# A change to a kernel

A Trainium2 kernel in Tile. Each change is traced through the code before it is run; then its result is given, and at the end why.

## The inputs

From the reference program:

~~~python
D_MODEL = 1024
BATCH = 1
SEQ = 256
DEPTH = 1
GRID_W = 64
CTX_LEN = 256
NORM_EPS = 1e-6
N_MOD = 6
NA_HEADS = 16
NA_HEAD_DIM = 64
NA_WIDTH = NA_HEADS * NA_HEAD_DIM
NA_KH = 8
NA_KW = 16
ROPE_BASE = 10000.0
SSD_WIDTH = 2 * D_MODEL
SSD_HEAD_DIM = 64
SSD_HEADS = SSD_WIDTH // SSD_HEAD_DIM
SSD_GROUPS = 4
SSD_STATE = 128
SSD_CONV = 5
SSD_CHUNK = 128
SSD_XBC = SSD_WIDTH + 2 * SSD_GROUPS * SSD_STATE
N_EXPERTS = 16
EXPERT_FF = 2048
EC_CAPACITY_FACTOR = 2
IN_COLS = 3 * NA_WIDTH + SSD_WIDTH + SSD_XBC + 2 * SSD_HEADS + 2 * D_MODEL
DEPTH_2 = 2
HEAD_DIM = 64
A_HEADS = 4
A_VDIM = 2 * HEAD_DIM
B_HEADS = 8
B_BRANCHES = ((128, 1), (512, 4), (2048, 16))
B_BLOCK = 128
C_HEADS = 16
C_Q_RANK = 384
C_KV_RANK = 256
C_NOPE = 64
C_ROPE = 32
C_VDIM = 64
C_SCALE = (C_NOPE + C_ROPE) ** -0.5
IDX_HEADS = 8
IDX_DIM = 64
IDX_ROPE = 32
TOPK_MAX = 256
Q_BLOCK = 128
D_FF = 4 * D_MODEL
PLE_DIM = 256
ROPE_THETA = 10000.0
EPS = 1e-6
N_EVEN = (DEPTH_2 + 1) // 2
F32 = jnp.float32
def setup_inputs(seed=0):
    out = dict(first_inputs(seed))
    for name, value in second_inputs(seed + 1).items():
        if name != "x":
            out[name + "_2"] = value
    return out
def setup_inputs(seed=0):
    import zlib
    import numpy as np
    out = dict(_drawn_inputs(seed))
    spreads = {}
    factors = {'norm_post_ffn': 3.268,
     'na_rpb': 7.136,
     'ssd_d_skip': 4.442,
     'g_cq_2': 2.743,
     'g_ckv_2': 5.435}
    for name, (base, spread) in spreads.items():
        noise = np.random.default_rng([zlib.crc32(name.encode()), seed]).standard_normal(out[name].shape)
        drawn = base * np.exp(spread * noise) if base else spread * noise
        out[name] = jnp.asarray(drawn.astype(out[name].dtype))
    for name, factor in factors.items():
        out[name] = (out[name] * factor).astype(out[name].dtype)
    return out
~~~

## The kernel

This version passes the check below. Parts that the changes do not touch are left out, as marked.

~~~python
import math
from contextlib import ExitStack
import numpy as np
import concourse.bass as bass
import concourse.tile as tile
from concourse import mybir
from concourse._compat import with_exitstack
F32 = mybir.dt.float32
F32R = mybir.dt.float32r
AF = mybir.ActivationFunctionType
OP = mybir.AluOpType
AX = mybir.AxisListType
PSUM = bass.MemoryType.PSUM
NEG = -1e30
class Streams:
    class Item:
        pass
    def __init__(self):
        self.now, self.live = 0.0, []
    def add(self, gen, rank):
        it = self.Item()
        it.gen, it.rank, it.wake, it.cond, it.done = gen, rank, self.now, None, False
        self.live.append(it)
        return it
# ... lines 25 to 47 left out
class Weights:
    class Piece:
        pass
    def __init__(self, nc, st, pool, raws, cuts, lat=3.5, pool_every=0):
        self.nc, self.st, self.pool, self.raws, self.cuts, self.lat = nc, st, pool, raws, cuts, lat
        self.blocks, self.order, self.loaded, self.cut, self.live = [], [], 0, 0, 0
        self.pool_every, self.raw_pool = pool_every, pool
    def plan(self, W, r0, kt, c0, n, uses=2, g=4, s=2, raw=False):
        parts = []
        for q in range(0, kt, g):
            k = min(g, kt - q)
            b = len(self.blocks)
            self.blocks.append([W[r0 + q * 128:r0 + (q + k) * 128, c0:c0 + n].rearrange("(k p) n -> p k n", p=128), k, n, None])
            for i in range(0, k, s):
                pc = self.Piece()
                pc.block, pc.s, pc.kk, pc.left, pc.hi, pc.raw = b, i, min(s, k - i), uses, None, raw
                pc.idx = len(self.order)
                self.order.append(pc)
                parts.append((q + i, pc.kk, pc))
        return parts
    def load(self):
        while self.loaded < min(self.order[self.cut].block + self.raws, len(self.blocks)):
            blk = self.blocks[self.loaded]
            raw = self.raw_pool.tile([128, 2048], F32, name=f"wraw{self.loaded}", tag="wraw", bufs=self.raws)
            blk[3] = raw[:, :blk[1] * blk[2]].rearrange("p (k n) -> p k n", k=blk[1])
            self.nc.sync.dma_start(blk[3], blk[0])
            self.loaded += 1
    def pump(self):
        nc = self.nc
        while self.cut < len(self.order) and self.live < self.cuts:
# ... lines 78 to 85 left out
            hi, lo = (self.pool.tile([128, 1024], F32R, name=f"w{p}{self.cut}", tag="w" + p, bufs=self.cuts) for p in "hl")
# ... lines 87 to 93 left out
            self.live += 1
    def get(self, pc):
        yield lambda: self.has(pc)
        if pc.ready > self.st.now:
            yield pc.ready - self.st.now
    def has(self, pc):
        self.pump()
        return pc.hi is not None
    def use(self, pc):
        pc.left -= 1
        if not pc.left and not pc.raw:
            self.live -= 1
            self.pump()
P = dict(swq=1, side=(1, 3), d1a=2, raws1=3, cuts1=4, d2a=25, dl=20, lowu=1, pe1=0, raws2=2, cuts2=3, ering=15, eringx=2, ekeep=1, raws=3, cuts=5, pe3=0, d4=16, d2=12, d1=4, depth=3,
# ... lines 108 to 110 left out
def tile_kernel(ctx: ExitStack, tc: tile.TileContext, A, out, dbg=None):
# ... lines 112 to 114 left out
    def nm(s):
        uid[0] += 1
        return f"{s}_{uid[0]}"
    def dump(key, ap, dst=None):
        if key in dbg:
            nc.gpsimd.dma_start(dbg[key] if dst is None else dst(dbg[key]), ap)
    def phase(name, es, side=None):
        return es.enter_context(tc.tile_pool(name=name, bufs=1, side=side, reuse_waits="tile"))
    cst = phase("cst", ctx)
    st = Streams()
    ready = set()
    cx = {}
    L = {}
    def has(*keys):
        return lambda: all(k in ready for k in keys)
    def psum_phase(es, **banks):
        cx["psum"] = es.enter_context(tc.tile_pool(name="psum", bufs=1, space=PSUM, reuse_waits="tile"))
        cx["banks"] = banks
    def heap_phase(name, es, side=None, **bufs):
        cx["heap"] = phase(name, es, side)
        cx["bufs"] = bufs
    def bank(tag, *shape):
        return cx["psum"].tile([128] + list(shape or (512,)), F32, name=nm(tag), tag=tag, bufs=cx["banks"][tag])
    def buf(kb, shape, dt=F32):
        return cx["heap"].tile([128] + list(shape), dt, name=nm(f"d{kb}"), tag=f"d{kb}", bufs=cx["bufs"][f"d{kb}"])
    def pair(kb, kt, n=128):
        return tuple(buf(kb, (kt, n), F32R) for _ in range(2))
    def low(shape, dt=F32):
        return cx["low"].tile([128] + list(shape), dt, name=nm("dl"), tag="dl", bufs=P["dl"])
    def low_pair():
        return tuple(low((4, 128), F32R) for _ in range(2))
    def tagged(tag, shape, bufs, dt=F32):
        return cx["heap"].tile([128] + list(shape), dt, name=nm(tag), tag=tag, bufs=bufs)
    def col(n=1, bufs=16):
        return cst.tile([128, n], F32, name=nm("col"), tag=f"col{n}", bufs=bufs)
    pin = tc.keep_in_program_order
    def late(*a):
        return pin(dma(*a))
    dma = nc.gpsimd.dma_start if P["swq"] else nc.scalar.dma_start
    tri = cst.tile([128, 6, 128], F32, name="tri")
    nc.scalar.dma_start(tri, A["tri"])
    ident, m_gt, m_lt, m_le, m_ge, ones = (tri[:, i, :] for i in range(6))
    nhalf = cst.tile([128, 1], F32, name="nhalf")
    nc.gpsimd.memset(nhalf, -0.5)
    eps1024 = cst.tile([128, 1], F32, name="eps1024")
    nc.gpsimd.memset(eps1024, 1024e-6)
    def mm(out, lhsT, rhs, start, stop, rate=1.7e-3):
        nc.tensor.matmul(out, lhsT, rhs, start=start, stop=stop)
        st.now += rate * rhs.free_size()
    def tr(out, in_):
        nc.tensor.transpose(out, in_, ident)
        st.now += 0.11
    def mm3(ps, ah, al, bh, bl, first, last):
        nc.tensor.matmul(ps, ah, bh, start=first, stop=False)
        nc.tensor.matmul(ps, ah, bl, start=False, stop=False)
        nc.tensor.matmul(ps, al, bh, start=False, stop=last)
        st.now += 3 * max(0.213, 0.422e-3 * bh.free_size())
    def put(hi, lo, src):
        nc.scalar.activation(hi, src, AF.Copy)
        nc.vector.tensor_tensor(lo, src, hi.bitcast(F32), op=OP.subtract)
    def pool_tt(out, a, b, op):
        nc.gpsimd.tensor_tensor(out, a, b, op=op)
    def silu(dst, x, tmp):
        nc.scalar.activation(tmp, x, AF.Tanh, scale=0.5)
        nc.vector.scalar_tensor_tensor(tmp, tmp, 1.0, x, op0=OP.add, op1=OP.mult)
        nc.vector.tensor_scalar(dst, tmp, 0.5, None, op0=OP.mult)
    def sq_sum(src, n, dst):
        nc.scalar.activation(cst.tile([128, 1024], F32, name=nm("junk"), tag="junk", bufs=1)[:, 0:n], src, AF.Square, accum_out=dst)
    def rstd(src, n):
        ss, t, r = col(), col(), col()
        sq_sum(src, n, ss)
        nc.vector.tensor_scalar(t, ss, 1.0 / n, 1e-6, op0=OP.mult, op1=OP.add)
        nc.gpsimd.tensor_tensor(r, t, nhalf, op=OP.pow)
        return r
    def rstd32(halves):
        ss, s, q = col(2), col(), col()
        for c, y in enumerate(halves):
            sq_sum(y, 512, ss[:, c:c + 1])
        yield 1.5
        nc.vector.scalar_tensor_tensor(s, ss[:, 0:1], ss[:, 1:2], eps1024, op0=OP.add, op1=OP.add)
        nc.gpsimd.tensor_tensor(q, s, nhalf, op=OP.pow)
        yield 0.6
        return q
    def resid(dst, halves, grow, tmp=None):
        q = yield from rstd32(halves)
        for c, y in enumerate(halves):
            cols = slice(c * 512, c * 512 + 512)
            d = tmp() if tmp else tagged("rt", (512,), 2)
            nc.vector.scalar_tensor_tensor(d, y, q, grow[:, cols], op0=OP.mult, op1=OP.mult)
            nc.vector.tensor_tensor(dst[:, cols], dst[:, cols], d, op=OP.add)
            yield 1.6
    def row(pool, src, n, name, **kw):
        t = pool.tile([128, n], F32, name=name, **kw)
        late(t, bass.AP(tensor=src.tensor, offset=src.offset, ap=[[0, 128], [1, n]]))
        return t
    def lin(sp, kt0, n, parts, ps, first=True, last=True, wait=None):
        wts = cx["wts"]
        for i, (q, kk, pc) in enumerate(parts):
            yield from wts.get(pc)
            if wait:
                yield has(*[wait(q + j) for j in range(kk)])
            for j in range(kk):
                mm3(ps[:, :n], sp[0][:, kt0 + q + j, :], sp[1][:, kt0 + q + j, :], pc.hi[:, j, :], pc.lo[:, j, :],
                    first and i + j == 0, last and i == len(parts) - 1 and j == kk - 1)
            wts.use(pc)
            yield 0
    def plan(W, r0, KT, c0, ncols, n=512, **kw):
        return [cx["wts"].plan(W, r0, KT, c0 + c, min(n, ncols - c), **kw) for c in range(0, ncols, n)]
    def several(gens, depth, key, rank):
        active = []
        for g in gens:
            yield lambda: sum(not a.done for a in active) < depth
            active.append(st.add(g, rank))
        yield lambda: all(a.done for a in active)
        ready.add(key)
    res = phase("res", ctx)
    x1 = [res.tile([128, 1024], F32, name=f"x1_{t}") for t in range(2)]
    early = ExitStack()
    cx["wts"] = Weights(nc, st, phase("w1", early), P["raws1"], P["cuts1"], pool_every=P["pe1"])
    cx["low"] = phase("low", early)
    psum_phase(early, L=4, tp=2, S=2)
    heap_phase("h1", early, d2=P["d2a"], d1=P["d1a"])
    pre = phase("pre", early)
    cx["wts"].raw_pool = phase("w1r", early)
    W = A["w_in"]
    XBC0, DT0, GATE0 = 5120, 8192, 8256
    def plan_T(c0, ncols):
        return plan(W, 0, 8, c0, ncols, 256, uses=1, g=8, s=4)
    def plan_nat(c0, ncols, uses):
        return plan(W, 0, 8, c0, ncols, uses=uses)
    def plan_ada(blk):
        L["ada", blk] = plan(A["w_ada"], 0, 8, blk * 512, 512, uses=1, g=4, s=4, raw=True)[0]
    for blk in (2, 0, 3, 1):
        plan_ada(blk)
    L["dt"] = plan_T(DT0, 128)
    L["B"] = plan_T(XBC0 + 2048, 512)
    L["C"] = plan_T(XBC0 + 2560, 512)
    def plan_xs(g):
        L["xs", g] = plan_T(XBC0 + g * 512, 512)
    def plan_z(g):
        L["z", g] = plan_nat(3072 + g * 512, 512, 1)[0]
        plan_ada(4 + 2 * g)
        plan_ada(5 + 2 * g)
    def plan_br(g):
        L["br", g] = plan(A["w_br_ssd"], g * 512, 4, 0, 1024, uses=1)
    ORDER = ["xs0", "xs1", "z0", "br0", "xs2", "z1", "br1", "xs3", "z2", "br2", "gate2", "z3", "br3"]
    for what in ORDER:
        if what == "gate2":
            L["gate2"] = plan_nat(GATE0 + 1024, 1024, 1)
        else:
            dict(xs=plan_xs, z=plan_z, br=plan_br)[what[:-1]](int(what[-1]))
    for hf in range(2):
        for i, x in enumerate("qkv"):
            L[x, hf] = plan_nat(i * 1024 + hf * 512, 512, 1)[0]
    L["gate1"] = plan_nat(GATE0, 1024, 2)
    for hf in range(2):
        L["br_na", hf] = plan(A["w_br_na"], hf * 512, 4, 0, 1024)
    L["w_out"] = plan(A["w_out"], 0, 8, 0, 1024)
    cc = pre.tile([128, 8, 2], F32, name="cc")
    nc.scalar.dma_start(cc, A["cc"])
    cz = pre.tile([128, 8, 32], F32, name="cz")
    nc.gpsimd.memset(cz, 0.0)
    silu(cz[:, :, 0:2], cc, pre.tile([128, 8, 2], F32, name="cct"))
    bada = res.tile([128, 48], F32, name="bada")
    nc.scalar.dma_start(bada, A["b_ada_cols"])
    mod = res.tile([128, 48, 2], F32, name="mod")
    gpre = res.tile([128, 2, 8], F32, name="gpre")
    nc.scalar.dma_start(gpre, A["n_pre_cols"])
    gs2, rrow = res.tile([128, 8], F32, name="gs2"), res.tile([128, 16], F32, name="rrow")
    wr, wrs = (cx["low"].tile([128, 8, 16], F32, name=x) for x in ("wr", "wrs"))
    nc.scalar.dma_start(wr, A["w_router"].rearrange("(k p) n -> p k n", p=128))
    aff = res.tile([128, 2, 16], F32, name="aff")
    rx = [res.tile([128, 1], F32, name=f"rx{t}") for t in range(2)]
    iota = res.tile([128, 32], F32, name="iota")
    nc.scalar.dma_start(iota, A["iota"])
    hT = tuple(pre.tile([128, 8, 512], F32R, name="hT" + x) for x in "hl")
    def ada(blk):
        ps = bank("L")
        for g, (_, _, pc) in enumerate(L["ada", blk]):
            yield from cx["wts"].get(pc)
            for j in range(4):
                mm(ps[32 * j:32 * j + 32, :], cz[:, 4 * g + j, :], pc.hi[:, j, :], g == 0, g == 1, 0.46e-3)
            cx["wts"].use(pc)
            yield 0
        def tail():
            arow = buf(2, (512,))
            nc.vector.tensor_copy(arow, ps)
            yield 1.2
            tp = bank("tp", 4, 128)
            for b in range(4):
                tr(tp[:, b, :], arow[:, b * 128:(b + 1) * 128])
            m = mod[:, 4 * blk:4 * blk + 4, :]
            nc.vector.tensor_reduce(m, tp.rearrange("p b (j i) -> p b i j", j=4)[:, :, 0:2, :], axis=AX.X, op=OP.add)
            nc.vector.tensor_tensor(m, m, bada[:, 4 * blk:4 * blk + 4, None].to_broadcast([128, 4, 2]), op=OP.add)
            yield 0.6
            ready.add(("mod", blk))
        st.add(tail(), 0)
    xh = []
    def load_x():
        for t in range(4):
            x = [buf(2, (512,)) for _ in range(2)]
            for c in range(2):
                nc.scalar.dma_start(x[c], A["x" if t < 2 else "ctx"][(t % 2) * 128:(t % 2 + 1) * 128, c * 512:(c + 1) * 512])
            q = yield from rstd32(x)
            for c in range(2):
                nc.vector.tensor_scalar(x[c], x[c], q, 32.0, op0=OP.mult, op1=OP.mult)
            xh.append(x)
        yield 1.0
        ready.add("xh")
    def make_h():
        gs1 = pre.tile([128, 8, 2], F32, name="gs1")
        yield has("xh")
        for hf in range(2):
            yield has(("mod", 2 + hf), ("mod", hf))
            ks = slice(4 * hf, 4 * hf + 4)
            nc.vector.scalar_tensor_tensor(gs1[:, ks, :], mod[:, 8 + 4 * hf:12 + 4 * hf, :], 1.0,
                                           gpre[:, 0, ks, None].to_broadcast([128, 4, 2]), op0=OP.add, op1=OP.mult)
            for kt in range(4 * hf, 4 * hf + 4):
                tp = bank("tp", 4, 128)
                for t in range(4):
                    tr(tp[:, t, :], xh[t][hf][:, (kt % 4) * 128:(kt % 4 + 1) * 128])
                hf_ = buf(2, (512,))
                tv = tp.rearrange("p t n -> p (t n)")
                nc.scalar.activation(hf_[:, 0:256], tv[:, 0:256], AF.Identity, scale=gs1[:, kt, 0:1], bias=mod[:, kt, 0:1])
                nc.vector.tensor_scalar(hf_[:, 256:512], tv[:, 256:512], gs1[:, kt, 1:2], mod[:, kt, 1:2],
                                        op0=OP.mult, op1=OP.add)
                put(hT[0][:, kt, :], hT[1][:, kt, :], hf_)
                dump("hT", hf_, lambda d: d[:, kt, :])
                yield 0.9
                ready.add(("h", kt))
    cw = pre.tile([128, 24, 6], F32, name="cw")
    nc.scalar.dma_start(cw, A["conv_cols"])
    dsk = row(pre, A["ssd_d_skip"][0], 32, "dsk")
    dtc = pre.tile([128, 2, 64], F32, name="dtc")
    nc.scalar.dma_start(dtc, A["dt_rows"])
    rp = pre.tile([128, 2, 4, 32], F32, name="rp")
    nc.scalar.dma_start(rp, A["rope2d"])
    dt = pre.tile([128, 4, 64], F32, name="dt")
    a = pre.tile([128, 4, 64], F32, name="a")
    ex = pre.tile([128, 12, 32], F32, name="ex")
    nc.vector.tensor_scalar(cw, cw, 0.5, None, op0=OP.mult)
    sel = pre.tile([128, 12], F32, name="sel")
    nc.scalar.dma_start(sel, A["sel"])
    identr = pre.tile([128, 128], F32R, name="identr")
    nc.scalar.activation(identr, ident, AF.Copy)
    never = pre.tile([128, 2, 128], F32R, name="never")
    nc.scalar.activation(never, tri[:, 1:3, :], AF.Copy, scale=NEG)
    R, V = [], []
    def lin_T(key, T, evac, wait=None):
        for c, parts in enumerate(L[key]):
            n = parts[0][2].hi.shape[2] if parts[0][2].hi is not None else (128 if key == "dt" else 256)
            for b in range(n // 128):
                ps = bank("L")
                for i, (q, kk, pc) in enumerate(parts):
                    yield from cx["wts"].get(pc)
                    for j in range(kk):
                        if wait:
                            yield has(wait(q + j))
                        cols = slice(b * 128, b * 128 + 128)
                        mm3(ps[:, :T], pc.hi[:, j, cols], pc.lo[:, j, cols], hT[0][:, q + j, :T], hT[1][:, q + j, :T],
                            i + j == 0, i == len(parts) - 1 and j == kk - 1)
                    if b == n // 128 - 1:
                        cx["wts"].use(pc)
                    yield 0
                st.add(evac(2 * c + b, ps), 0)
    def lin_nat(key, sp, toks, evac, chunks=None):
        for c, parts in enumerate(L[key] if chunks is None else [L[key]]):
            pss = [bank("L") for _ in toks]
            for i, (q, kk, pc) in enumerate(parts):
                yield from cx["wts"].get(pc)
                for ti, t in enumerate(toks):
                    for j in range(kk):
                        x = sp(t)
                        mm3(pss[ti], x[0][:, q + j, :], x[1][:, q + j, :], pc.hi[:, j, :], pc.lo[:, j, :],
                            i + j == 0, i == len(parts) - 1 and j == kk - 1)
                    if i == len(parts) - 1:
                        st.add(evac(ti, c, pss[ti]), 0)
                    yield 0
                cx["wts"].use(pc)
    def h_tok(t):
        return tuple(x[:, :, t * 128:(t + 1) * 128] for x in hT)
    def ev_dt(b, ps):
        dtT = buf(2, (512,))
        nc.scalar.activation(dtT, ps, AF.Copy)
        yield 1.2
        tp = bank("tp", 4, 128)
        for t in range(4):
# ... lines 402 to 408 left out
        expA = pre.tile([128, 64], F32, name="expA")
# ... lines 410 to 422 left out
        nc.vector.tensor_scalar(dtx, dtx, 0.0, None, op0=OP.max)
        nc.vector.scalar_tensor_tensor(dt, dtq, 2.0, dtx, op0=OP.mult, op1=OP.add)
        nc.vector.scalar_tensor_tensor(a, dt, -1.0, expA[:, None, :].to_broadcast([128, 4, 64]), op0=OP.mult, op1=OP.mult)
        dump("dt", dt)
        yield 3.0
        cs = bank("tp", 12, 32)
        F, Bw = slice(0, 32), slice(32, 64)
        jobs = [[(m_le, 0, F)], [(m_ge, 0, Bw)], [(m_le, 1, F)], [(m_ge, 1, Bw)], [(m_gt, 0, F)], [(m_lt, 1, Bw)],
                [(m_gt, 2, F), (ones, 3, F)], [(m_gt, 3, F)], [(m_lt, 2, Bw)], [(m_lt, 3, Bw), (ones, 2, Bw)],
                [(ones, 0, F)], [(ones, 1, Bw)]]
        for i, job in enumerate(jobs):
            for k, (m, t, hs) in enumerate(job):
                mm(cs[:, i, :], m, a[:, t, hs], k == 0, k == len(job) - 1, 7e-3)
        nc.scalar.activation(ex, cs, AF.Exp)
        yield 1.0
        for i, t, hs in ((4, 0, F), (5, 1, Bw), (6, 2, F), (7, 3, F), (8, 2, Bw), (9, 3, Bw)):
            nc.vector.tensor_tensor(ex[:, i, :], ex[:, i, :], dt[:, t, hs], op=OP.mult)
        tot = bank("tp", 4, 128)
        for i in range(4):
            c, d = divmod(i, 2)
            for j in range(4):
                mm(tot[32 * j:32 * j + 32, i, :], a[:, c, d * 32:(d + 1) * 32], (m_le, m_ge)[d], True, True, 0.6e-3)
        hi, lo = buf(2, (4, 128), F32R), buf(2, (4, 128), F32R)
        put(hi, lo, tot)
        V.append(low( (4, 128)))
        nc.gpsimd.memset(V[0][0:64], 1.0)
        yield 1.5
        for rows, x in ((slice(64, 96), hi), (slice(96, 128), lo)):
            nc.vector.tensor_scalar(V[0][rows], x[rows].bitcast(F32), -1.0, None, op0=OP.mult)
        for i in range(4):
            r = low((4, 128), F32R)
            for rows, x in ((slice(0, 32), hi), (slice(32, 64), lo)):
                nc.vector.tensor_tensor(r[rows], sel[rows, 0:4, None].to_broadcast([32, 4, 128]),
                                        x[rows, i, None, :].bitcast(F32).to_broadcast([32, 4, 128]), op=OP.mult)
# ... lines 457 to 460 left out
    def conv(ps, ch, T, dst=None):
# ... lines 462 to 483 left out
        yield P["lat_silu"]
        dst = acc[:, :T] if dst is None else dst
        nc.vector.scalar_tensor_tensor(dst, th[:, :T], 1.0, acc[:, :T], op0=OP.add, op1=OP.mult)
        yield 1.0
        return dst
    Bn = [low((512,)) for _ in range(4)]
    BT = [low((4, 128)) for _ in range(2)]
    CT = [low((4, 128)) for _ in range(2)]
    xs = {}
    def ev_tok(ch, b, ps, dst, extra=None):
        o = yield from conv(ps, ch, 512)
        if extra:
            extra(o)
        tp = bank("tp", 4, 128)
        for t in range(4):
            tr(tp[:, t, :], o[:, t * 128:(t + 1) * 128])
        for t in range(4):
            nc.scalar.activation(dst[t][:, b * 128:(b + 1) * 128], tp[:, t, :], AF.Copy)
        yield 1.0
    def ev_B(b, ps):
        def keep(o):
            for c in range(2):
                nc.gpsimd.tensor_copy(BT[c][:, b, :], o[:, c * 128:(c + 1) * 128])
        yield from ev_tok(16 + b, b, ps, Bn, keep)
        ready.add(("B", b))
    def ev_C(b, ps):
        o = yield from conv(ps, 20 + b, 256)
        for c in range(2):
            nc.gpsimd.tensor_copy(CT[c][:, b, :], o[:, c * 128:(c + 1) * 128])
        yield 0.8
        ready.add(("C", b))
    def h8(x):
        return x.rearrange("p (h d) -> p h d", h=8)
    def ssd(g):
        yield has("ex", ("B", g), ("C", g), *(("xs", g, b) for b in range(4)))
        x = xs[g]
        hs = slice(g * 8, g * 8 + 8)
        hsb = slice(32 + g * 8, 32 + g * 8 + 8)
        gn = slice(g * 128, (g + 1) * 128)
        def scaled(t, w, pool):
            o = buf(2, (512,))
            wb = w[:, :, None].to_broadcast([128, 8, 64])
            if pool:
                pool_tt(h8(o), h8(x[t]), wb, OP.mult)
            else:
                nc.vector.tensor_tensor(h8(o), h8(x[t]), wb, op=OP.mult)
            return o
        H = {}
# ... lines 532 to 547 left out
        def chunk(c):
# ... lines 549 to 560 left out
            for hf in range(2):
                E = []
# ... lines 563 to 594 left out
            nc.vector.tensor_tensor(y, y, yd.rearrange("p b n -> p (b n)"), op=OP.add)
            dump("ssd", y, lambda d: d[c, :, g * 512:(g + 1) * 512])
            ys[g, c] = y
            yield 0.8
            ready.add(("y", g, c))
        yield from several([chunk(c) for c in range(2)], P["sdepth"], ("ssd", g), 1)
    ys, uT = {}, {}
    def ev_z(g):
        def ev(ti, _, ps):
# ... lines 604 to 607 left out
            dma(ssn, A["ssd_norm"][0:1, g * 512:(g + 1) * 512].partition_broadcast(128))
            yield has(("y", g, ti))
            u = ys.pop((g, ti))
            nc.vector.scalar_tensor_tensor(u, sz, 0.5, u, op0=OP.mult, op1=OP.mult)
# ... lines 612 to 617 left out
            for b in range(4):
                tr(tp[:, b, :], u[:, b * 128:(b + 1) * 128])
            uT[g, ti] = low_pair() if P["lowu"] else pair(2, 4)
            put(*uT[g, ti], tp)
            yield 1.5
            ready.add(("uT", g, ti))
        return ev
    def ev_br(g):
        def ev(ti, c, ps):
            o = x1[ti][:, c * 512:(c + 1) * 512]
            if g == 0:
                nc.scalar.activation(o, ps, AF.Copy)
            else:
                nc.vector.tensor_tensor(o, o, ps, op=OP.add)
            ready.add(("um", g, ti, c))
            yield 0.1
        return ev
    sg2 = {}
    def ev_gate2(ti, c, ps):
        sg2[ti, c] = buf(2, (512,))
        nc.scalar.activation(sg2[ti, c], ps, AF.Tanh, scale=0.5)
        yield has(("um", 3, ti, c))
        o = x1[ti][:, c * 512:(c + 1) * 512]
        nc.vector.scalar_tensor_tensor(o, sg2[ti, c], 1.0, o, op0=OP.add, op1=OP.mult)
        if c:
            dump("ussd", x1[ti], lambda d: d[ti])
    qz, kT, vn, oT = {}, {}, {}, {}
    def rope2d(dst, ps, ti, base):
        v, d = (x.rearrange("p (h a f i) -> p h a f i", h=8, a=2, f=2) for x in (ps, dst))
        cos, sin = (rp[:, ti, b, :].rearrange("p (a i) -> p a i", a=2)[:, None].to_broadcast([128, 8, 2, 16])
                    for b in (base, base + 1))
        mv = buf(2, (512,)).rearrange("p (f h a i) -> p f h a i", f=2, h=8, a=2)
        for f in range(2):
            nc.vector.tensor_tensor(d[:, :, :, f, :], v[:, :, :, f, :], cos, op=OP.mult)
            nc.vector.tensor_tensor(mv[:, f], v[:, :, :, 1 - f, :], sin, op=OP.mult)
        nc.gpsimd.tensor_tensor(d[:, :, :, 0, :], d[:, :, :, 0, :], mv[:, 0], op=OP.subtract)
        nc.gpsimd.tensor_tensor(d[:, :, :, 1, :], d[:, :, :, 1, :], mv[:, 1], op=OP.add)
    def ev_qk(kind, hf):
        def ev(ti, _, ps):
            n = buf(2, (512,))
            if ti < 2:
                rope2d(n, ps, ti, 2 * kind)
                yield P["lat_rope"]
            else:
                nc.scalar.activation(n, ps, AF.Copy)
                yield 1.2
# ... lines 664 to 666 left out
            if kind:
                kT[hf, ti] = buf(2, (4, 128))
                nc.scalar.activation(kT[hf, ti], tp, AF.Copy)
            else:
                for s in range(2):
                    q = qz[hf, ti, s] = buf(2, (4, 128))
# ... lines 673 to 677 left out
    def ev_v(hf):
        def ev(ti, _, ps):
            vn[hf, ti] = buf(2, (512,))
            nc.scalar.activation(vn[hf, ti], ps, AF.Copy)
            yield 1.0
            ready.add(("v", hf, ti))
        return ev
    def na_pair(hf, pr, t):
        bt = [buf(2, (512,)) for _ in range(2)]
        for s in range(2):
            o = 128 - 128 * t
            dma(bt[s][:, 0:256], A["na_bias"][hf * 8 + 2 * pr + s][:, o:o + 256])
            nc.gpsimd.memset(bt[s][:, 256:512], 0.0)
        yield has(("q", hf, t), *((x, hf, b) for x in "kv" for b in range(4)))
        Ss, mx = [], col(8)
        for s in range(2):
            ps = bank("S")
            for b in range(4):
                mm(ps[:, b * 128:(b + 1) * 128], qz[hf, t, s][:, pr, :], kT[hf, b][:, pr, :], True, True)
            S = buf(2, (512,))
            nc.vector.tensor_tensor_reduce(out=S, in0=ps, in1=bt[s], op0=OP.add, op1=OP.max, scale=1.0,
                                           scalar=-3e38, accum_out=mx[:, s:s + 1])
            Ss.append(S)
            yield 0.5
        nc.vector.tensor_scalar(mx[:, 2:4], mx[:, 0:2], -1.0, None, op0=OP.mult)
        yield P["lat_sm"]
        for s in range(2):
            nc.scalar.activation(Ss[s], Ss[s], AF.Exp, bias=mx[:, 2 + s:3 + s], accum_out=mx[:, 4 + s:5 + s])
        yield P["lat_exp"] + 0.3
        nc.vector.reciprocal(mx[:, 6:8], mx[:, 4:6])
        for s in range(2):
            nc.vector.tensor_scalar(Ss[s], Ss[s], mx[:, 6 + s:7 + s], None, op0=OP.mult)
        yield P["lat_nrm"]
        pT = []
        for s in range(2):
            tp = bank("tp", 4, 128)
            for b in range(4):
                tr(tp[:, b, :], Ss[s][:, b * 128:(b + 1) * 128])
            p = buf(2, (4, 128))
            if s:
                nc.vector.tensor_copy(p, tp)
            else:
                nc.scalar.activation(p, tp, AF.Copy)
            pT.append(p)
        yield P["lat_tp"]
        po = bank("tp", 128)
        for b in range(4):
            for s in range(2):
                c0 = (2 * pr + s) * 64
                mm(po[s * 64:(s + 1) * 64, :], vn[hf, b][:, c0:c0 + 64], pT[s][:, b, :], b == 0, b == 3, 0.9e-3)
        put(oT[hf, t][0][:, pr, :], oT[hf, t][1][:, pr, :], po)
        yield 0.8
    def attend(hf):
        for t in range(2):
            oT[hf, t] = low_pair()
        yield from several([na_pair(hf, pr, t) for pr in range(4) for t in range(2)], P["ndepth"], ("na", hf), 1)
    def main():
        for blk in (2, 0, 3, 1):
            yield from ada(blk)
        if dbg.get("stop") == "h":
            return
        wait = lambda k: ("h", k)
        yield from lin_T("dt", 512, ev_dt, wait)
        yield from lin_T("B", 512, ev_B)
        yield from lin_T("C", 256, ev_C)
        st.add(ssds(), 1)
        for what in ORDER:
            if what == "gate2":
                yield from lin_nat("gate2", h_tok, [0, 1], ev_gate2)
                continue
            kind, g = what[:-1], int(what[-1])
            if kind == "xs":
                if g > 1:
                    yield has(("ssd", g - 2))
                xs[g] = [buf(2, (512,)) for _ in range(4)]
                def ev(b, ps, g=g):
                    yield from ev_tok(g * 4 + b, b, ps, xs[g])
                    ready.add(("xs", g, b))
                yield from lin_T(("xs", g), 512, ev)
            elif kind == "z":
                yield from lin_nat(("z", g), h_tok, [0, 1], ev_z(g), 1)
                yield from ada(4 + 2 * g)
                yield from ada(5 + 2 * g)
            else:
                yield has(("uT", g, 0), ("uT", g, 1))
                yield from lin_nat(("br", g), lambda t, g=g: uT[g, t], [0, 1], ev_br(g))
        if dbg.get("stop") == "ssd":
            return
        for hf in range(2):
            yield from lin_nat(("q", hf), h_tok, [0, 1], ev_qk(0, hf), 1)
            yield from lin_nat(("k", hf), h_tok, range(4), ev_qk(1, hf), 1)
            yield from lin_nat(("v", hf), h_tok, range(4), ev_v(hf), 1)
            if hf == 0:
                st.add(attend_all(), 1)
        st.add(router_rows(), 1.5)
        for t in range(2):
            st.add(merge(t), 2 + t)
    def ssds():
        for g in range(4):
            yield from ssd(g)
    def attend_all():
        for hf in range(2):
            yield from attend(hf)
    def merge(t):
# ... lines 782 to 788 left out
        for hf in range(2):
            yield has(("na", hf))
            for c in range(2):
                yield from lin(oT[hf, t], 0, 512, L["br_na", hf][c], acc[c], hf == 0, hf == 1)
        for c in range(2):
            o = x1[t][:, c * 512:(c + 1) * 512]
            nc.vector.scalar_tensor_tensor(sg[c], sg[c], 1.0, acc[c], op0=OP.add, op1=OP.mult)
            pool_tt(o, o, sg[c], OP.add)
        dump("umix", x1[t], lambda d: d[t])
        if dbg.get("stop") != "attn":
            yield from mix(t)
    grow1, xt = [], {}
    def mod_row(dst, chunk, tag, tmp):
        for hf in range(2):
            dg = tmp()
            for b in range(4):
                k = chunk * 8 + hf * 4 + b
                nc.vector.tensor_scalar(dg[:, b, :], ident, mod[:, k, 0:1], None, op0=OP.mult)
            pb = bank(tag)
            mm(pb, ones, dg.rearrange("p b n -> p (b n)"), True, True)
            nc.vector.tensor_tensor(dst[hf], dst[hf], pb, op=OP.mult)
    def router_rows():
        yield has(*[("mod", b) for b in range(12)])
        for t in range(2):
            for c in range(2):
# ... lines 814 to 822 left out
        nc.vector.tensor_tensor(wr, wr, gs2[:, :, None].to_broadcast([128, 8, 16]), op=OP.mult)
        mod_row(grow1, 2, "S", lambda: low((4, 128)))
        yield 0.5
        ps = bank("S", 16)
        for kt in range(8):
            mm(ps, ones, wrs[:, kt, :], kt == 0, kt == 7)
        nc.vector.tensor_copy(rrow, ps)
    def mix(t):
        sp = [low_pair() for _ in range(2)]
        for c in range(2):
            tp = bank("tp", 4, 128)
            for b in range(4):
                tr(tp[:, b, :], x1[t][:, (4 * c + b) * 128:(4 * c + b + 1) * 128])
            hi, lo = sp[c]
            nc.scalar.activation(hi, tp, AF.Copy, scale=0.5)
            nc.vector.scalar_tensor_tensor(lo, tp, 0.5, hi.bitcast(F32), op0=OP.mult, op1=OP.subtract)
        yield 1.5
        acc = [bank("L") for _ in range(2)]
# ... lines 841 to 850 left out
        for c in range(2):
            cols = slice(c * 512, c * 512 + 512)
            d = low((512,))
            nc.vector.scalar_tensor_tensor(d, acc[c], q, grow1[c], op0=OP.mult, op1=OP.mult)
            nc.vector.tensor_tensor(x1[t][:, cols], xt[t, c], d, op=OP.add)
        x1T = []
        for c in range(2):
# ... lines 858 to 862 left out
            if c:
                nc.vector.tensor_copy(x1T[c], tp)
            else:
                nc.scalar.activation(x1T[c], tp, AF.Copy)
        for c in range(2):
            sq_sum(x1[t][:, c * 512:c * 512 + 512], 512, ss2[:, c:c + 1])
        dump("x1", x1[t], lambda d: d[t])
        yield 0.8
        for kt in range(8):
# ... lines 872 to 890 left out
    early.close()
    if dbg.get("stop") in ("h", "ssd", "attn", "mix"):
        return
    def plan_mlp(i):
        for f in range(9):
            if f < 8:
                L["in", i, f] = plan(A["w_mlp_in"][i], 0, 8, f * 512, 512)[0]
            if f:
                L["out", i, f - 1] = plan(A["w_mlp_out"][i], (f - 1) * 512, 4, 0, 1024)
        L["gate", i] = plan(A["w_ple_gate"][i], 0, 8, 0, 1024)
# ... lines 901 to 918 left out
    def load_c(name, shape):
        t = pc.tile([128, *shape], F32, name="c_" + name)
        late(t, A[name])
        return t
    def gain_row(gain):
        g = pc.tile([128, 1024], F32, name=nm("g"), tag="g", bufs=2)
        late(g, bass.AP(tensor=gain.tensor, offset=gain.offset, ap=[[0, 128], [1, 1024]]))
        return g
    def ple_load(i):
        ppT[i] = [pc.tile([128, 2, 256], dt, name=nm("pp" + x), tag="pp" + x, bufs=1)
                  for x, dt in (("h", F32R), ("l", F32R), ("t", F32))]
        late(ppT[i][2], A["p_T"][i].rearrange("(k p) n -> p k n", p=128))
    def ple_split(i):
        put(*ppT[i])
    heap_phase("me", me, "right")
    NE, NX = P["ering"], P["eringx"]
    slots = []
# ... lines 936 to 939 left out
    def load_e(ap, k, n):
        i = cx["nload"]
        cx["nload"] += 1
        s = i if i < NE + NX else (i - NX - NE) % NE
        t = slots[s][0].tile([128, k, n], F32, name=nm("ew"), tag="ew")
        nc.sync.dma_start(t if k > 1 else t[:, 0, :], ap)
        return t
    def drop_slots(n):
        while len(slots) > n:
            slots.pop()[1].close()
    xg = cx["heap"].tile([128, 8, 512], F32, name="xg")
    oh = cx["heap"].tile([128, 2, 16, 32], F32, name="oh")
# ... lines 952 to 961 left out
    tp = bank("tp", 2, 128)
    for t in range(2):
        tr(tp[0:16, t, :], aff[:, t, :])
    work, sel_, code = (rp_.tile([128, 256], F32, name=x)[0:16] for x in ("tkw", "tksel", "code"))
    m8 = rp_.tile([128, 8], F32, name="m8")[0:16]
    src = tp[0:16].rearrange("p t n -> p (t n)")
    for _ in range(4):
# ... lines 969 to 974 left out
    tp = bank("tp", 2, 16)
    for t in range(2):
        nc.tensor.transpose(tp[:, t, :], code[:, t * 128:(t + 1) * 128], ident[0:16, 0:16])
    codeT = rp_.tile([128, 2, 16], F32, name="codeT")
    nc.vector.tensor_copy(codeT, tp)
    ohr = rp_.tile([128, 2, 16, 32], F32R, name="ohr")
# ... lines 981 to 985 left out
    def load_ed(e, kc):
        return load_e(A["w_ed"][e, kc * 256:(kc + 1) * 256, :].rearrange("(k p) n -> p k n", p=128), 2, 1024)
    def gather(kt):
        ps = bank("tp")
        for i in range(4):
            t, p = divmod(i, 2)
            nc.tensor.matmul(ps, xcut[t, kt // 4][p][:, kt % 4 * 128:kt % 4 * 128 + 128], ohr[:, t].rearrange("p e s -> p (e s)"),
                             start=i == 0, stop=i == 3)
        if kt % 2:
            nc.vector.tensor_scalar(xg[:, kt, :], ps, gs2[:, kt:kt + 1], mod[:, 24 + kt, 0:1], op0=OP.mult, op1=OP.add)
        else:
            nc.scalar.activation(xg[:, kt, :], ps, AF.Identity, scale=gs2[:, kt:kt + 1], bias=mod[:, 24 + kt, 0:1])
    for kt in range(2):
        gather(kt)
    for e in range(16):
# ... lines 1001 to 1022 left out
        if e == 5:
            lam = pc.tile([128, 8], F32, name="lam")
# ... lines 1025 to 1041 left out
        tp = bank("tp", 4, 128)
# ... lines 1043 to 1052 left out
        G = tagged("G", (2, 128), 2)
# ... lines 1054 to 1126 left out
        ps = bank("S", 2, 256)
# ... lines 1128 to 1135 left out
        tp = bank("tp", 2, t + 1, 128)
# ... lines 1137 to 1149 left out
    def ple_proj(t, i):
        pe[i, t] = buf(4, (1024,))
        sp = tuple(x[:, :, t * 128:(t + 1) * 128] for x in ppT[i])
        for c in range(2):
            ps = bank("S")
            yield from lin(sp, 0, 512, L["ple", i][c], ps)
            nc.vector.tensor_copy(pe[i, t][:, c * 512:(c + 1) * 512], ps)
    def out_proj(t, sp, groups, gain, key):
        acc = [bank("X") for _ in range(2)]
        if key not in gains:
            gains[key] = gain_row(gain)
            nc.gpsimd.tensor_scalar(gains[key], gains[key], 32.0, None, op0=OP.mult)
        for g, (k, kt0, pcs) in enumerate(groups):
            yield has(k)
            for c in range(2):
                yield from lin(sp, kt0, 512, pcs[c], acc[c], g == 0, g == len(groups) - 1)
        yield from resid(h[t], acc, gains[key])
        dump(key, h[t], lambda d: d[t])
    def relu_T(t, ps, r, key):
        m = buf(2, (512,))
        nc.scalar.activation(m, ps, AF.Relu, scale=r)
# ... lines 1171 to 1173 left out
        tp = bank("tp", 4, 128)
# ... lines 1175 to 1221 left out
    def zero_q():
        q = buf(4, (4, 2, 128))
        for s in range(2):
            nc.gpsimd.memset(q[(1 - s) * 64:(2 - s) * 64, :, s, :], 0.0)
        return q
# ... lines 1227 to 1239 left out
        tp = bank("tp", 4, 128)
# ... lines 1241 to 1250 left out
    def rope2(dst, src, nh, half, cos, sin):
        cb, sb = (x[:, None, :].to_broadcast([128, nh, half]) for x in (cos, sin))
        a_, b_ = src[:, :, 0:half], src[:, :, half:2 * half]
        mv = buf(2, (512,))[:, :2 * nh * half].rearrange("p (f h i) -> p f h i", f=2, h=nh)
        nc.vector.tensor_tensor(mv[:, 0], b_, sb, op=OP.mult)
        nc.vector.tensor_tensor(mv[:, 1], a_, sb, op=OP.mult)
        nc.vector.tensor_tensor(dst[:, :, 0:half], a_, cb, op=OP.mult)
        nc.vector.tensor_tensor(dst[:, :, half:2 * half], b_, cb, op=OP.mult)
        nc.gpsimd.tensor_tensor(dst[:, :, 0:half], dst[:, :, 0:half], mv[:, 0], op=OP.subtract)
        nc.gpsimd.tensor_tensor(dst[:, :, half:2 * half], dst[:, :, half:2 * half], mv[:, 1], op=OP.add)
# ... lines 1261 to 1263 left out
        ps = bank("S", 2, 256)
# ... lines 1265 to 1274 left out
        tp = bank("tp", t + 1, 128)
# ... lines 1276 to 1287 left out
    def mixer_ab(t):
        hn, r = yield from pre_T(t, 0)
        rpr = bp.tile([128, 4, 32], F32, name=nm("rpr"), tag="rpr", bufs=2)
# ... lines 1291 to 1305 left out
        def diff():
            yield from several([diff_head(t, hd, ao) for hd in range(4)], P["depth"], ("A0", t), 0.5)
            tp = bank("tp", 4, 128)
            for b in range(4):
                tr(tp[:, b, :], ao[:, b * 128:(b + 1) * 128])
            put(sp[0][:, 0:4, :], sp[1][:, 0:4, :], tp)
            yield 1.5
            ready.add(("A", t))
# ... lines 1314 to 1317 left out
    CS = 96 ** -0.5
    def c16(t, i):
        return rp16[:, t, i, :]
    def heads_T(x, dst, keys):
        yield P["lat_rope"]
        tp = bank("tp", 4, 128)
        for j in range(4):
            tr(tp[0:96, j, :], x[:, j, :])
        nc.scalar.activation(dst[0:96], tp[0:96], AF.Copy)
        yield 1.2
        ready.add(keys)
# ... lines 1329 to 1334 left out
        tp = bank("tp", 4, 128)
# ... lines 1336 to 1341 left out
    def index(t, qiz, wi):
        nk = 128 * (t + 1)
        sc = bp.tile([128, 256], F32, name=nm("isc"), tag="isc", bufs=2)[:, :nk]
# ... lines 1345 to 1358 left out
        for _ in range(8):
# ... lines 1360 to 1368 left out
    def mixer_c(t):
        hn, rr = yield from pre_T(t, 2)
        pc = buf(4, (744,))
# ... lines 1372 to 1379 left out
        krn = bp.tile([128, 32], F32, name=nm("krn"), tag="krn", bufs=2)
        wi = bp.tile([128, 8], F32, name=nm("wi"), tag="wi", bufs=2)
        ps_n = []
        for (c0, n, k0, sp), r in zip(jobs, rs):
# ... lines 1384 to 1395 left out
        for (c0, n, k0, sp), o in zip(jobs, ps_n):
# ... lines 1397 to 1404 left out
        tp = bank("tp", 128)
        tr(tp, kd)
        kiT[t] = bp.tile([128, 128], F32, name=nm("kiT"), tag="kiT", bufs=2)
# ... lines 1408 to 1411 left out
        ps = bank("X")
# ... lines 1413 to 1444 left out
        def keys(pr):
            g = pr // 2
            return [("cq", g, t), ("mask", t)] + [("ck", g, b) for b in range(t + 1)] + [("cv", b) for b in range(t + 1)]
        st.add(several([head_pair(t, lambda s, pr=pr: qT[pr // 4][:, (2 * pr + s) % 8, :],
                                  lambda b, s, pr=pr: kT[b][pr // 4][:, (2 * pr + s) % 8, :],
                                  lambda b, s, pr=pr: vc[b][:, (2 * pr + s) * 64:(2 * pr + s + 1) * 64],
                                  smask[t], sp, pr, keys(pr)) for pr in range(8)], P["depth"], ("C", t), 0.5), 0.4)
        yield from out_proj(t, sp, [(("C", t), 0, L["c_out"])], A["g_mix_post"][1], "c")
    def block(t):
        yield from mixer_ab(t)
        yield from mlp_ple(t, 0)
        if dbg.get("stop") == "l0":
            return
        yield from mixer_c(t)
        yield from mlp_ple(t, 1)
# ... lines 1460 to 1465 left out
_OUTS = [((256, 1024), "float32")]
F = np.float32
def _tri():
    p, f = np.arange(128)[:, None], np.arange(128)[None, :]
    return np.stack([p == f, p > f, p < f, p <= f, p >= f, p >= 0 * f], axis=1).astype(F)
def _angles(n, half):
    inv = (10000.0 ** (-np.arange(half, dtype=F) / F(half))).astype(F)
    return n.astype(F)[:, None] * inv[None, :]
def _rope_tables(ang, scale):
    c, s = np.cos(ang).astype(F), np.sin(ang).astype(F)
    t = np.stack([c * F(scale), s * F(scale), c, s], axis=1)
    return np.ascontiguousarray(t.reshape(2, 128, 4, -1).transpose(1, 0, 2, 3))
def _masks():
    i, j = np.arange(256)[:, None], np.arange(256)[None, :]
    causal = i >= j
    d = i - j
    m = (causal & (d <= 128)).astype(int) + (causal & (d % 4 == 0)) + (causal & (d % 16 == 0))
    t = np.stack([np.where(causal, 0.0, NEG), np.where(m > 0, np.log(np.maximum(m, 1)), NEG)]).astype(F)
    return np.ascontiguousarray(t.reshape(2, 2, 128, 256).transpose(2, 0, 1, 3))
def _na_bias(rpb):
    r2, qc = np.divmod(np.arange(128), 64)
    kr, kc = np.divmod(np.arange(384), 64)
    dr = np.clip(kr[None, :] - 2 - r2[:, None] + 7, 0, 14)
    dc = np.clip(kc[None, :] - qc[:, None] + 15, 0, 30)
    start = np.clip(qc - 8, 0, 48)[:, None]
    ok = (kc[None, :] >= start) & (kc[None, :] < start + 16)
    return np.where(ok[None], rpb[:, dr, dc], F(NEG))
def _cols(v):
    return np.ascontiguousarray(v.reshape(-1, 128).T)
def layout(I):
    g = {k: np.asarray(v) for k, v in I.items()}
    pos = np.arange(256)
    D = {}
# ... lines 1499 to 1538 left out
def kernel(**inputs):
# ... lines 1540 to 1542 left out
    arrays, A = {}, {}
    for name, arr in layout(inputs).items():
        arrays[f"in_{name}_dram"] = arr
        A[name] = nc.dram_tensor(f"in_{name}_dram", arr.shape, mybir.dt.from_np(arr.dtype), kind="ExternalInput").ap()
    shape, dtype = _OUTS[0]
    out = nc.dram_tensor("out_0_dram", shape, mybir.dt.from_np(np.dtype(dtype)), kind="ExternalOutput").ap()
# ... lines 1549 to 1553 left out
~~~

## The check

Each version is built for the chip and then run in the instruction-level simulator with its race detector on. The run must end, and the outputs must be finite and agree with the reference within bounds. A version can fail by a data race, a semaphore race, a deadlock, NaN or inf, wrong values, a read of memory that it has not written, or a refusal by the build. The simulator fills memory that was never written with NaN and refuses most reads of bytes that still belong to an earlier tile. Tile gives a tile its slot at its first write; tiles of one tag take their slots in the order in which the code first writes them, while other ready work may be reordered; a deadlock over slots is found when the kernel is built.

## Change 1, to the kernel above

~~~diff
--- before.py
+++ after.py
@@ -244,11 +244,15 @@
         return plan(W, 0, 8, c0, ncols, uses=uses)
     def plan_ada(blk):
         L["ada", blk] = plan(A["w_ada"], 0, 8, blk * 512, 512, uses=1, g=4, s=4, raw=True)[0]
-    for blk in (2, 0, 3, 1):
-        plan_ada(blk)
+    def plan_half(k, c0, ncols):
+        return plan(W, 512 * k, 4, c0, ncols, uses=1, g=4, s=1024 // ncols)[0]
+    for k in range(2):
+        plan_ada(2 + k)
+        plan_ada(k)
+        L["B", k] = plan_half(k, XBC0 + 2048, 512)
+        L["C", k] = plan_half(k, XBC0 + 2560, 256)
     L["dt"] = plan_T(DT0, 128)
-    L["B"] = plan_T(XBC0 + 2048, 512)
-    L["C"] = plan_T(XBC0 + 2560, 512)
+    L["C"] = plan_T(XBC0 + 2816, 256)
     def plan_xs(g):
         L["xs", g] = plan_T(XBC0 + g * 512, 512)
     def plan_z(g):
@@ -310,11 +314,13 @@
             ready.add(("mod", blk))
         st.add(tail(), 0)
     xh = []
+    xin = [[buf(2, (512,)) for _ in range(2)] for _ in range(4)]
+    for t in range(4):
+        for c in range(2):
+            nc.sync.dma_start(xin[t][c], A["x" if t < 2 else "ctx"][(t % 2) * 128:(t % 2 + 1) * 128, c * 512:(c + 1) * 512])
     def load_x():
         for t in range(4):
-            x = [buf(2, (512,)) for _ in range(2)]
-            for c in range(2):
-                nc.scalar.dma_start(x[c], A["x" if t < 2 else "ctx"][(t % 2) * 128:(t % 2 + 1) * 128, c * 512:(c + 1) * 512])
+            x = xin[t]
             q = yield from rstd32(x)
             for c in range(2):
                 nc.vector.tensor_scalar(x[c], x[c], q, 32.0, op0=OP.mult, op1=OP.mult)
@@ -377,6 +383,19 @@
                         cx["wts"].use(pc)
                     yield 0
                 st.add(evac(2 * c + b, ps), 0)
+    def lin_half(k, key, pss, T, evac):
+        for q, kk, pc in L[key]:
+            yield from cx["wts"].get(pc)
+            for b, ps in enumerate(pss):
+                for j in range(kk):
+                    kt = 4 * k + q + j
+                    yield has(("h", kt))
+                    cols = slice(b * 128, b * 128 + 128)
+                    mm3(ps[:, :T], pc.hi[:, j, cols], pc.lo[:, j, cols], hT[0][:, kt, :T], hT[1][:, kt, :T], kt == 0, kt == 7)
+                if kt == 7:
+                    st.add(evac(b, ps), 0)
+            cx["wts"].use(pc)
+            yield 0
     def lin_nat(key, sp, toks, evac, chunks=None):
         for c, parts in enumerate(L[key] if chunks is None else [L[key]]):
             pss = [bank("L") for _ in toks]
@@ -732,14 +751,16 @@
             oT[hf, t] = low_pair()
         yield from several([na_pair(hf, pr, t) for pr in range(4) for t in range(2)], P["ndepth"], ("na", hf), 1)
     def main():
-        for blk in (2, 0, 3, 1):
-            yield from ada(blk)
+        bB, bC = [bank("L") for _ in range(4)], [bank("S") for _ in range(2)]
+        for k in range(2):
+            yield from ada(2 + k)
+            yield from ada(k)
+            yield from lin_half(k, ("B", k), bB, 512, ev_B)
+            yield from lin_half(k, ("C", k), bC, 256, ev_C)
         if dbg.get("stop") == "h":
             return
-        wait = lambda k: ("h", k)
-        yield from lin_T("dt", 512, ev_dt, wait)
-        yield from lin_T("B", 512, ev_B)
-        yield from lin_T("C", 256, ev_C)
+        yield from lin_T("dt", 512, ev_dt)
+        yield from lin_T("C", 256, lambda b, ps: ev_C(2 + b, ps))
         st.add(ssds(), 1)
         for what in ORDER:
             if what == "gate2":
~~~

### Trace

1. The diff, hunk by hunk.
 - Plan: the `w_ada` blocks are now planned as 2, 0, then 3, 1. Half-K pieces `L["B", k]` (512 columns) and `L["C", k]` (256 columns) follow each pair. `L["C"]` shrinks to the last 256 columns.
 - Input: `xin` takes eight `d2` tiles up front, filled by `nc.sync.dma_start`; `load_x` reads those.
 - New `lin_half`: it accumulates into PSUM tiles handed to it and calls `evac` only at `kt == 7`.
 - `main`: `bB` is four `bank("L")` tiles and `bC` is two `bank("S")` tiles. Both are held across two trips of ada, ada, B half, C half. `dt` and the second half of `C` follow.

2. Plan order against use. `plan_half(k, XBC0 + 2048, 512)` calls `plan(W, 512 * k, 4, ...)`: g=4 makes one block, and s=1024//512=2 makes two pieces of kk=2, n=512, which is 1024 elements. That matches the `[128, 1024]` cut tiles. For C, s=1024//256=4 gives one piece of kk=4, n=256, again 1024. The raw block is 4*512=2048 elements, which fits `wraw`. The order planned is ada2, ada0, B0, C0, ada3, ada1, B1, C1, dt, C, and `main` consumes in the same order. Rows 512*k match `kt = 4*k + q + j`. This agrees.

3. Column and channel bookkeeping. The B half covers XBC0+2048 to +2560, with b=0..3 passed to `ev_B(b, ps)`, which uses channels 16+b. The C half covers +2560 to +2816, with b=0,1. The remaining `L["C"]` starts at +2816, and `ev_C(2 + b, ps)` gets 2 and 3. In `lin_T`, c=0 only, so 2*c+b is 0, 1. All four C blocks are covered once. The keys `("C", k)` and `"C"` are distinct.

4. `xin`. The eight tiles are written by `nc.sync.dma_start` before `load_x` reads them, under the same names, and `x = xin[t]` is what `rstd32` and the scaling use. Tag `d2` has `P["d2a"]` = 25 slots; the old version also held eight x tiles until `make_h` had transposed them. The DMA is a plain HWDGE copy. Does this read unwritten bytes? No: both halves of all four tiles are filled by the double loop.

5. Accumulation flags. `mm3(..., kt == 0, kt == 7)` puts `start` only on the first matmul of kt=0 and `stop` on the last of kt=7. Each `ps` is one bank of its own: 512 fp32 for B, and the first 256 columns for C. The Trainium skill states that a start matmul clears the written bits of its whole bank in the quadrants written. Other groups live in other banks if they hold separate slots, so the partial sums would survive the pause between halves. That depends on the banks really staying held, which leads to the slot count.

6. PSUM slots. `psum_phase(early, L=4, tp=2, S=2)` gives tag `L` four slots, and 4+2+2=8 banks uses all of PSUM. `bank` passes `bufs=cx["banks"][tag]`, so four. A slot is given at first write, so the `tile()` calls for `bB` at the head of `main` take nothing yet.
 First writes under tag `L`, in code order:
 - `ada(2)`: `ps = bank("L")`, slot 0.
 - `ada(0)`: slot 1.
 - `lin_half(0, ("B", 0), bB, ...)`: bB[0] slot 2, bB[1] slot 3. bB[2] reuses slot 0 after the ada(2) tail's `tensor_copy(arow, ps)`, and bB[3] reuses slot 1 after the ada(0) tail.
 At this point all four slots hold bB[0..3], each with kt 0..3 accumulated.

7. Trip k=1. `yield from ada(3)` does `ps = bank("L")` and writes it with `mm(ps[32 * j:...], ...)`. This is the seventh tile of the tag. Which slot can it have? Its tag has only four, all holding `bB`. A `bB` tile is released after its last accessor. That accessor is no earlier than the `kt == 7` matmul in `lin_half(1, ("B", 1), bB, ...)`, followed by `ev_B`'s read of `ps` in the evac.

8. Could `bB` finish before ada(3)? Its second half reads `hT[0][:, kt, :T]` for kt=4..7. Those columns are written in `make_h` with hf=1, by `put(hT[0][:, kt, :], ...)`, from values scaled with `gs1[:, kt, 0:1]` and biased with `mod[:, kt, 0:1]`. `gs1[:, 4:8]` is computed from `mod[:, 12:16, :]`, which is blk 3, and the bias `mod[:, 4:8]` is blk 1. `mod` for blk 3 is written by the tail of `ada(3)` from that very `ps`. So the data chain is: ada(3) matmul → tail → `mod` blk 3 → `gs1` → `hT` kt 4..7 → B second half → release of a `bB` slot → ada(3) matmul. It is a closed cycle.

9. Can reordering escape it? Other ready work may move ahead, but ada(3) cannot precede the `bB` first writes, since tiles of one tag are first written in code order. Even with ada(3) moved ahead, ada(1) would be in the same position by code order. Could ada(3) use another tag? `bank("L")` is fixed there. Do the `tp` or `S` slots help? They are separate tags. Does tracing itself stall? No: `has(("h", 4))` waits in `lin_half` while the other generators issue ada(3) and its tail, so Python issues everything and the cycle is left to slot allocation at build.

10. Remaining places, briefly. `bC` on tag `S` holds both of its banks until kt=7; no printed user of `S` writes between the two halves, as attention and router come later. Unseen lines of `ssd`'s chunk also run only after `ssds` is added. `ev_dt` and `conv` are partly left out and do not bear on step 8, where the matmuls alone keep `bB` alive.

11. Weighing. Indices, pieces and flags are sound. The four `L` banks all held over `ada(3)` and `ada(1)`, which need a fifth and feed the very data that would free them, form a cycle that holds on every schedule. The kernel is expected to stop at build with a slot deadlock, before any run.

Verdict before the run: it deadlocks (chance of passing: 3 in 100).

### Result

The version deadlocked.

~~~text
DeadlockException: Deadlock detected!
Tile L_57_412 (needed by I-413, InstMatmult from kernel.py::162) is waiting for a slot of tag 'L' of pool 'psum' (bufs=4); all of that tag's slots are held by L_22_162, L_23_163, L_24_164, L_25_165.
Tile wraw9_199 (needed by I-200, InstDMACopy from kernel.py::73) is waiting for a slot of tag 'wraw' of pool 'w1r' (bufs=3); all of that tag's slots are held by wraw6_181, wraw7_191, wraw8_197.
If the tiles on a line above must be live at the same time, raise bufs= for their tag or give some of them another tag.
  line 1570, in kernel: with tile.TileContext(nc) as tc:
~~~

## Trying a fix

Steps 6 to 8 found this fault. `L_57_412` is `ada(3)`'s `ps`; `L_22_162` to `L_25_165` are `bB`. `wraw9_199`, second block of `ada(1)`, waits behind ada blocks `wraw6_181`, `wraw7_191` and `wraw8_197`. Only trip k=1 needs a bank of another tag; `tp` turns over.

~~~diff
--- before.py
+++ after.py
@@ -293,6 +293,6 @@
     nc.scalar.dma_start(iota, A["iota"])
     hT = tuple(pre.tile([128, 8, 512], F32R, name="hT" + x) for x in "hl")
-    def ada(blk):
-        ps = bank("L")
+    def ada(blk, tag="L"):
+        ps = bank(tag)
         for g, (_, _, pc) in enumerate(L["ada", blk]):
             yield from cx["wts"].get(pc)
@@ -754,6 +754,6 @@
         bB, bC = [bank("L") for _ in range(4)], [bank("S") for _ in range(2)]
         for k in range(2):
-            yield from ada(2 + k)
-            yield from ada(k)
+            yield from ada(2 + k, "tp" if k else "L")
+            yield from ada(k, "tp" if k else "L")
             yield from lin_half(k, ("B", k), bB, 512, ev_B)
             yield from lin_half(k, ("C", k), bC, 256, ev_C)
~~~

On `tp`, `ada(3)` and `ada(1)` wait only for transposes of the first half of `make_h`, which do not need block 3 or 1. Their own banks are freed by `tensor_copy(arow, ps)`, so both tails can follow, and the weight blocks drain. The PSUM total stays eight banks. The risk is a later slot cycle that this one hid, perhaps in `d2` or in the left-out `conv`; the printed counts show none. Chance of passing: 85 in 100.

The patched version passed the check.

The run confirms that moving the k=1 `ada` tiles to `tp` cures the fault for the check; the patched version was not run on a chip. All of the change stays. What it gives up is room on `tp`, now shared with the tails and `make_h`. The forecast's "wait only for transposes of the first half of `make_h`" is false: the waits are for the reads that free those tiles, and the tails of `ada(2)` and `ada(0)` use `tp` too, as does `ada(3)` itself ahead of `ada(1)`.

## Why change 1 failed

The rule is implied by the message: a slot is reusable only when its tile is done, so a tile held open must not need, for its own closing, another tile that waits for its slot. In the old `main` all four `ada` calls came before `lin_T` took banks, so `hT` depended on no bank held open for an unfinished sum.

On a chip. The build stops while the instructions are being ordered, so no program exists and nothing reaches a chip.

The trace in hindsight. The verdict before the run was right. Steps 6 to 8 decided it.

One sentence of step 9 is false: it is not other generators that issue `ada(3)` while `lin_half` waits for `("h", 4)`. `main` itself issues `ada(3)` and `ada(1)` before it enters `lin_half` in trip k=1, and of that chain only the tails and `make_h` run beside the wait. The conclusion drawn there, that tracing does not stall, still holds. For the rest, step 9 rested on the stated slot order and step 10 set `ssd`'s unseen lines aside; the results contradict neither. The sound indexing of steps 2, 3 and 5 gains support, since the patched version keeps those lines and passed.

To carry over. When an accumulation is split so that its PSUM tiles stay open across other work, count the slots of their tag and check whether any tile needed in between, of that same tag, feeds the matmuls that would close them, directly or through other tiles and their slot waits.
